# A change to a kernel

A Trainium2 kernel in raw Bass. Each change is traced through the code before it is run; then its result is given, and at the end why.

## The inputs

From the reference program:

~~~python
D_MODEL = 2048
BATCH = 1
SEQ = 512
DEPTH = 1
GRID_W = 64
HEAD_DIM = 128
MIX_WIDTH = D_MODEL
NA_WIDTH = MIX_WIDTH // 2
DA_WIDTH = MIX_WIDTH - NA_WIDTH
NA_HEADS = NA_WIDTH // HEAD_DIM
DA_HEADS = DA_WIDTH // HEAD_DIM
DA_QK_DIM = HEAD_DIM // 2
NA_WIN_ROWS_MAX = 8
NA_WIN_COLS = 16
T5_BUCKETS = 32
T5_MAX_DIST = 128
D_FF = -(-8 * D_MODEL // (3 * 256)) * 256
Q_BLOCK = 128
EPS = 1e-6
PROJ_WIDTH = 3 * NA_WIDTH + 2 * DA_HEADS * 2 * DA_QK_DIM + DA_WIDTH
kernel_name = "hybrid_na_diffattn_adaln_block"
_drawn_inputs = setup_inputs
def setup_inputs(seed: int = 0) -> dict:
    key = jax.random.key(seed)
    ks = jax.random.split(key, 20)
    f32 = jnp.float32
    D = D_MODEL
    nrm = lambda k, shape, s: jax.random.normal(k, shape, f32) * s
    return {
        "x": nrm(ks[0], (BATCH, SEQ, D), 1.0),
        "c": nrm(ks[1], (BATCH, D), 1.0),
        "w_ada": nrm(ks[2], (DEPTH, D, 6 * D), 0.5 * D ** -0.5),
        "b_ada": nrm(ks[3], (DEPTH, 6 * D), 0.01),
        "norm1_g": 1.0 + nrm(ks[4], (DEPTH, D), 0.02),
        "w_in": nrm(ks[5], (DEPTH, D, PROJ_WIDTH), D ** -0.5),
        "na_rpb": nrm(ks[6], (DEPTH, NA_HEADS, 2 * NA_WIN_ROWS_MAX - 1, 2 * NA_WIN_COLS - 1), 0.5),
        "na_out_g": 1.0 + nrm(ks[7], (DEPTH, NA_WIDTH), 0.02),
        "da_lambda": nrm(ks[8], (DEPTH, 4, DA_QK_DIM), 0.1),
        "da_subln_g": 1.0 + nrm(ks[9], (DEPTH, HEAD_DIM), 0.02),
        "t5_table": nrm(ks[10], (T5_BUCKETS, DA_HEADS), 0.5),
        "w_out": nrm(ks[11], (DEPTH, MIX_WIDTH, D), MIX_WIDTH ** -0.5),
        "norm2_g": 1.0 + nrm(ks[12], (DEPTH, D), 0.02),
        "w_gate": nrm(ks[13], (DEPTH, D, D_FF), D ** -0.5),
        "w_up": nrm(ks[14], (DEPTH, D, D_FF), D ** -0.5),
        "w_down": nrm(ks[15], (DEPTH, D_FF, D), D_FF ** -0.5),
        "final_g": 1.0 + nrm(ks[16], (D,), 0.02),
    }
def setup_inputs(seed=0):
    import zlib
    import numpy as np
    out = dict(_drawn_inputs(seed))
    spreads = {}
    factors = {'b_ada': 3.978,
     'norm1_g': 8.0,
     'na_out_g': 8.0,
     'da_lambda': 5.745,
     'da_subln_g': 8.0,
     't5_table': 2.825,
     'norm2_g': 8.0,
     'final_g': 2.906}
    for name, (base, spread) in spreads.items():
        noise = np.random.default_rng([zlib.crc32(name.encode()), seed]).standard_normal(out[name].shape)
        drawn = base * np.exp(spread * noise) if base else spread * noise
        out[name] = __import__('jax').numpy.asarray(drawn.astype(out[name].dtype))
    for name, factor in factors.items():
        out[name] = (out[name] * factor).astype(out[name].dtype)
    return out
~~~

## The kernel

This version passes the check below. Parts that the changes do not touch are left out, as marked.

~~~python
import math
from contextlib import ExitStack
import numpy as np
import concourse.bass as bass
from concourse import mybir
from concourse.alu_op_type import AluOpType as ALU
F32 = mybir.dt.float32
F32R = mybir.dt.float32r
ACT = mybir.ActivationFunctionType
AX = mybir.AxisListType
P = 128
D = 2048
S = 512
KT = D // P
QB = S // P
NH = 16
NAH = 8
GW = 64
WIN = 16
RR, RC = 15, 31
GR = S // GW
TC = GW // QB
SUB = 8
# ... lines 24 to 28 left out
FF = 5632
FT = FF // P
CH = 4
# ... lines 32 to 44 stand in the diff
BIG = 1e30
LAG = 1
BW = 2 * (NAH - 1) * GW
RAW_A, RAW_B = 6, 4
FIRST = 2
KA, KB = 8, 5
# ... lines 51 to 58 left out
MLP0 = WO0 + 2 * KT
STR0 = MLP0 + 4 * NPL
DOWN0 = STR0 + NF * FS
# ... lines 62 to 68 stand in the diff
RAW_OF = {(0, 0): 0, (0, 1): 2, (1, 0): 3, (1, 1): 1}
GRP0 = NH + KT // 2
# ... lines 71 to 76 stand in the diff
    large = 8 + np.floor(2 * np.log2(np.maximum(n, 1) / 8) + 1e-9).astype(int)
    b = np.where(n < 8, n, np.minimum(large, 15))
    return [int(np.argmax(b == t)) for t in range(16)] + [S]
def layer(nc, x, c, w_ada, b_ada, norm1_g, w_first, w_in, rpb, na_g, lam_p, sub_g, t5, w_out, norm2_g, w_gu, w_down,
          final_g, out):
    ctx = ExitStack()
    with ctx:
# ... lines 84 to 87 left out
        def bank(name):
            return ctx.enter_context(nc.psum_tensor(name, [P, S], F32))
        h_at = (nc.sbuf_base + 31) // 32 * 32
        H = sb("H", 2 * KT * S, F32R)
# ... lines 92 to 127 left out
        TW = HALF * HS
# ... lines 129 to 134 left out
        T1, T2, T3 = [form_pair(f"T{i + 1}", overlay + 8 * i * TW) for i in range(3)]
# ... lines 136 to 139 left out
        H_f = nc.alloc_sbuf_tensor_at("H_f", [P, KT * S], F32, offset=h_at + KT * S * 4)
# ... lines 141 to 146 left out
        PT = [[split_att[:, S * (2 * i + w):S * (2 * i + w + 1)] for w in range(2)] for i in range(2)]
# ... lines 148 to 155 left out
        first = [att[:, 1024 * s:1024 * s + 1024] for s in range(8)]
# ... lines 157 to 160 left out
        rpb_d = nc.dram_tensor("rpb_d", [2 * PAD + NAH * RR * RC], F32, kind="Internal")
        t5_d = nc.dram_tensor("t5_d", [NAH, 1024], F32, kind="Internal")
        f_d = nc.dram_tensor("f_d", [FT, P, S], F32, kind="Internal")
        keys_d = nc.dram_tensor("keys_d", [NK, P, S], F32, kind="Internal")
        PS = ctx.enter_context(nc.psum_tensor("PS", [P, 2 * S], F32))
        Pb = [bank("P0"), PS[:, 0:S]]
        Sb = [PS[:, S:2 * S], bank("S1")]
        Tb = [bank("T0"), bank("T1")]
# ... lines 169 to 172 left out
        raw_in = [sem(f"raw_in{i}") for i in range(RAW_A)]
        hi_done, lo_done = sem("hi_done"), sem("lo_done")
# ... lines 175 to 210 left out
        x_new = sem("x_new")
        t_made, h2_hi = sem("t_made"), sem("h2_hi")
        mlp_ready = sem("mlp_ready")
        gated, f_made, f_hi = sem("gated"), sem("f_made"), sem("f_hi")
        t_step, t_hi, t_lo = sem("t_step"), sem("t_hi"), sem("t_lo")
        summed, p1_kept, b_kept, u_made = sem("summed"), sem("p1_kept"), sem("b_kept"), sem("u_made")
        c11_made, c12_made, c2_made, silu_made = sem("c11_made"), sem("c12_made"), sem("c2_made"), sem("silu_made")
        f_stored, f_ready = sem("f_stored"), sem("f_ready")
        f_in = [sem(f"f_in{i}") for i in range(7)]
# ... lines 220 to 228 left out
        def form_parts(slot):
            if slot < 2:
                hi, lo = w_parts(slot)
                return hi.rearrange("p (k c) -> p k c", c=HS), lo.rearrange("p (k c) -> p k c", c=HS)
            c0 = (slot - 3) * 4 * S
            return [h[:, c0:c0 + 4 * S].rearrange("p (k c) -> p k c", c=S)[:, :, HS:S] for h in (H_hi, H_lo)]
        def raw_part(slot):
            return raw[:, slot * PW:slot * PW + PW]
        def raw_form(slot):
            return raw_part(slot).rearrange("p (k c) -> p k c", c=HS)
        def nth(f):
            return f - (NPL - 1)
        def split_no(f, a, shift=0):
            if isinstance(f, int) and f in (NPL, FT) and a == "A11":
                return (STR0 if f == NPL else SD0) + 1
            return NF * f + (STR0 - NF * NPL + SPLIT_NO[a] + shift)
# ... lines 245 to 268 stand in the diff
            return [a[:, (HALF + j) * S:(HALF + j + 2) * S] for a in (H_hi, H_lo, H_f)]
        def down_no(c, i, q):
            return 4 * i + ((DOWN0, PD2)[c] + q)
        def plain_landed(slot, c, i):
# ... lines 273 to 285 stand in the diff
        def landings(slot, group):
            return 16 * group + 16 * (3, 3, 4, 4, 1 - NK, 1 - NK)[slot]
# ... lines 288 to 334 left out
        def _(sp):
# ... lines 336 to 478 left out
            def load_tiles(slot, i, m0, t0, n):
                done = 0
                while done < n:
                    ch, k = divmod(t0 + done, FC)
                    some = min(n - done, FC - k)
                    sp.dma_start(raw[:, slot * PW + done * P:slot * PW + (done + some) * P],
                                 w_down[bass.ds((i + i if t0 == 0 else 2 * i) + (m0 + ch * KT), 1)].rearrange("a p n -> (a p) n")[:, k * P:(k + some) * P])\
# ... lines 486 to 501 stand in the diff
                load_plain(0, 1, *ORDER[q])
            with sp.Fori(2, HALF) as i:
                for q in range(4):
                    sp.wait_ge(lo_done, down_no(0, i, q - 3))
                    load_plain(0, i, *BY_HALF[q])
            for q, slot in enumerate((3, 1, 0, 2)):
                sp.wait_ge(lo_done, SD0 - 3 + q)
# ... lines 509 to 540 left out
        def _(pe):
            def tile(bank, w, j, src_hi, src_lo, k, start, stop):
                wh, wl = w[0][:, j * P:j * P + P], w[1][:, j * P:j * P + P]
# ... lines 544 to 782 left out
            pair(MLP0, Pb, lambda k: pe.wait_ge(mlp_ready, k + 1))
# ... lines 784 to 788 left out
            def column(src, k0, c0, step):
                return [[a[:, (k0 + j) * step + c0:(k0 + j) * step + c0 + HS] for a in src[0:2]] for j in range(HALF)]
# ... lines 791 to 798 stand in the diff
                    opens, closes = part == ("lo" if low_first else "hi"), part == ("hi" if low_first else "lo")
                    for j in range(HALF):
                        w = (wh if part == "hi" else wl)[:, j // 2, (j % 2) * P:(j % 2) * P + P]
                        dst, x = (out, hi_lo(*rhs[j])) if part == "hi" else (out[:, 0, :], rhs[j][0])
                        mm = pe.matmul(dst, w, x, start=start and opens and j == 0, stop=closes and j == HALF - 1,
                                       skip_group_check=reopen)
                mm.then_inc(used, 1)
# ... lines 806 to 830 left out
            def down_pair(c, i, banks, banks_free, where, order=ORDER, f_wait=None):
                for q, (h, b) in enumerate(order):
                    opens, closes = (h, b) not in order[2:], (h, b) in order[2:]
                    if order == BY_TILE:
                        opens, closes = h == 0, h == 1
                    if opens:
# ... lines 837 to 893 stand in the diff
            def split(n, slot, raw_slot, count, cols=PW, slot_free=2):
                act.wait_ge(raw_in[raw_slot], count)
                if slot_free:
                    act.wait_ge(used, n + (1 - slot_free))
                act.activation(w_parts(slot)[0][:, 0:cols], raw[:, raw_slot * PW:raw_slot * PW + cols],
                               ACT.Copy).then_inc(hi_done, 1)
# ... lines 900 to 914 left out
            def take_v4(p, kind):
                if kind == "na":
                    last = NSUB - 1
                    dst, src = key_subs(vT, False), key_subs(Pb[1][:, :], True)
# ... lines 919 to 1119 left out
            def split_out(i, j, slot=None, slot_free=2):
                if j == 4:
                    i, j = i + 1, 0
                split(4 * i + (WO0 + j), j % 2 if slot is None else slot, j, landings(j, i + NH),
                      slot_free=slot_free)
# ... lines 1125 to 1158 left out
            def split_gu(f, j, slot_free=2):
                split(MLP0 + 4 * f + j, j % 2, j, landings(j, f + GRP0), slot_free=slot_free)
            def t_high_half(u):
# ... lines 1162 to 1174 stand in the diff
            for f in range(1, NPL):
                for j in range(1, 4):
# ... lines 1177 to 1181 left out
                act.activation(gate, Pb[0][:, :], ACT.Silu).then_inc(gated, 1)
# ... lines 1183 to 1192 left out
            def keep_11(f):
                act.wait_ge(used, form_no(f, 6))
                act.wait_ge(f_made, f)
                act.activation(gate_a, Pb[0][:, HS:S], ACT.Copy).then_inc(b_kept, 1)
# ... lines 1197 to 1200 left out
            def product_set(f, first=False, last=False):
# ... lines 1202 to 1208 left out
                if last:
                    split_down(0, 0, 0, slot_free=5)
# ... lines 1211 to 1218 stand in the diff
                product_set(f)
            def tile_high(parts):
                act.activation(parts[0], parts[2], ACT.Copy).then_inc(f_hi, 1)
# ... lines 1222 to 1228 stand in the diff
            def b2_high(j):
                f_landed(act, "b2", j)
# ... lines 1231 to 1259 stand in the diff
                t_high_down(2 * i - 4)
                split_down(0, i, 2, BY_HALF)
# ... lines 1262 to 1296 stand in the diff
            down_set(FT, first=True)
# ... lines 1298 to 1310 stand in the diff
                    split_down(1, i, q)
                split_down(1, i + 1, 0)
# ... lines 1313 to 1317 left out
        def _(dve):
            def split(n, slot, raw_slot, cols=PW):
                dve.wait_ge(hi_done, n + 1)
                hi, lo = w_parts(slot)
                dve.tensor_tensor(lo[:, 0:cols], raw[:, raw_slot * PW:raw_slot * PW + cols], hi[:, 0:cols].bitcast(F32),
                                  ALU.subtract).then_inc(lo_done, 1)
# ... lines 1324 to 1329 left out
            def ada(p, form, v):
                u, _ = ada_of(p, form)
# ... lines 1332 to 1751 left out
            def make_t(u):
# ... lines 1753 to 1761 left out
                dve.tensor_tensor(T3[2][:, half], b22, b12, ALU.subtract).then_inc(t_step, 1)
                dve.wait_ge(t_step, s0 + 3)
                dve.tensor_tensor(T2[2][:, half], b22, T1[2][:, half], ALU.add).then_inc(t_step, 1)
                dve.wait_ge(t_step, s0 + 5)
                dve.tensor_tensor(T4[2][:, half], T2[2][:, half], b21, ALU.subtract).then_inc(t_step, 1)
            def t_low(u):
                half = slice(u * HS, u * HS + HS)
# ... lines 1769 to 1777 stand in the diff
            def sum_3(f, shift=0):
                dve.wait_ge(raw_in[2], form_landed(2, f, shift))
                add_raw(0, 0, 2)
            def sum_1(f, shift=0):
                dve.wait_ge(raw_in[3], form_landed(3, f, shift))
                add_raw(2, 2, 3)
            def sum_2(f):
                dve.wait_ge(summed, 4 * f - (4 * NPL - 2))
                add_raw(3, 3, 0)
            def sum_4(f):
                dve.wait_ge(summed, 4 * f - (4 * NPL - 3))
                add_raw(1, 1, 3)
# ... lines 1790 to 1793 left out
            for f in range(1, NPL):
# ... lines 1795 to 1803 left out
                else:
                    split_form(NPL, "A11")
                    sum_3(NPL)
                    sum_1(NPL)
                dve.wait_ge(gated, f + 1)
# ... lines 1809 to 1816 stand in the diff
                dve.tensor_tensor(p1s, Tb[0][:, 0:S], p1s, ALU.subtract).then_inc(u_made, 1)
            def u_2_fold(f):
                dve.wait_ge(u_made, 4 * f - (4 * NPL - 1))
                dve.tensor_tensor(u2, p1s[:, 0:HS], p1s[:, HS:S], ALU.add).then_inc(u_made, 1)
            def u_3a(f, shift=0):
                dve.wait_ge(used, form_no(f, 4, shift))
                dve.wait_ge(u_made, 4 * f - (4 * NPL - 2))
                dve.tensor_tensor(u3, u2, Sb[1][:, 0:HS], ALU.subtract).then_inc(u_made, 1)
            def u_3b(f):
                dve.wait_ge(u_made, 4 * f - (4 * NPL - 3))
                dve.tensor_tensor(u3, u3, Sb[1][:, HS:S], ALU.subtract).then_inc(u_made, 1)
            def c_2(f, shift=0):
# ... lines 1829 to 1836 left out
            def c_11(f):
                dve.wait_ge(b_kept, nth(f))
                dve.tensor_tensor(gate_a, gate_a, Pb[0][:, 0:HS], ALU.add).then_inc(c11_made, 1)
# ... lines 1840 to 1850 left out
            def product_set(f, first=False, last=False):
# ... lines 1852 to 1861 left out
                    f_product(f - 1)
                u_2_fold(f)
# ... lines 1864 to 1870 stand in the diff
                split_form(f, "S4")
# ... lines 1872 to 1878 stand in the diff
                    sum_2(f + 1)
            split_form(NPL, "A22")
# ... lines 1881 to 1884 left out
            def tile_low(parts, n):
                dve.wait_ge(f_hi, n)
# ... lines 1887 to 1899 stand in the diff
                update_x(2 * i + b, bank, 5 * KT, down_no(c, i, q) + 1)
            def make_t_down(u):
# ... lines 1902 to 1904 left out
                dve.tensor_tensor(T1[2][:, half], b11, b12, ALU.subtract).then_inc(t_step, 1)
                dve.tensor_tensor(T3[2][:, half], b22, b12, ALU.subtract).then_inc(t_step, 1)
                dve.wait_ge(t_step, s0 + 1)
                dve.tensor_tensor(T2[2][:, half], b22, T1[2][:, half], ALU.add).then_inc(t_step, 1)
                dve.wait_ge(t_step, s0 + 3)
                dve.tensor_tensor(T4[2][:, half], T2[2][:, half], b21, ALU.subtract).then_inc(t_step, 1)
            def t_low_down(u):
                half = slice(u * HS, u * HS + HS)
                for i, (hi, lo, full) in enumerate((T1, T3, T2, T4)):
# ... lines 1914 to 1940 stand in the diff
            dve.wait_ge(used, down_no(0, 2, 0))
            for i in range(2, 6):
# ... lines 1943 to 1951 left out
                add_down(0, i, 0, BY_HALF)
                add_down(0, i, 1, BY_HALF)
# ... lines 1954 to 1974 stand in the diff
                return dve.scalar_tensor_tensor(xp, part, mod[:, bass.ds(2 * f + (5 * KT - 2 * FT + b), 1)], xp,
                                                ALU.mult, ALU.add)
            def x_11a(f):
                dve.wait_ge(used, form_no(f, 6, SHIFT))
                add_x(x_part(f, 0, 0), Pb[0][:, 0:HS], f, 0).then_inc(b_kept, 1)
            def x_11b(f):
                dve.wait_ge(b_kept, nth(f))
                add_x(x_part(f, 0, 0), Pb[0][:, HS:S], f, 0).then_inc(c11_made, 1)
            def x_12a(f):
                dve.wait_ge(used, form_no(f, 7, SHIFT))
                add_x(x_part(f, 0, 1), Sb[0][:, 0:HS], f, 0).then_inc(c12_made, 1)
            def c_12(f):
                dve.wait_ge(u_made, 4 * f - (4 * NPL - 4))
                dve.wait_ge(x_new, 2 * f + (2 * KT - 2 * FT))
                dve.tensor_tensor(gate_b, Sb[0][:, HS:S], u2, ALU.subtract).then_inc(c12_made, 1)
            def x_12b(f):
                dve.wait_ge(c12_made, 2 * f - (2 * NPL - 2))
                add_x(x_part(f, 0, 1), gate_b, f, 0).then_inc(x_new, 1)
# ... lines 1993 to 2022 stand in the diff
                split_form(f, "S4", SHIFT)
                c_2(f, SHIFT)
# ... lines 2025 to 2028 left out
                x_11b(f)
                if not last:
# ... lines 2031 to 2051 stand in the diff
                    update_x(2 * i + b, banks[b], 5 * KT, down_no(1, i, 2 + b) + 1)
            def plain_pair(i, banks):
                for q in range(1, 4):
# ... lines 2055 to 2072 left out
        def _(pool):
# ... lines 2074 to 2088 left out
            for t in range(16):
                lo, hi = starts[t], starts[t + 1]
# ... lines 2091 to 2160 left out
            with pool.Fori(0, KT - 1) as m:
                pool.wait_ge(x_new, m + 1)
                add_square(m, m + NAH)
            def store_f(f):
                pool.wait_ge(f_made, f + 1)
                pool.dma_start(f_d.ap()[bass.ds(f, 1)].rearrange("a p n -> (a p) n"), ftile).then_inc(f_stored, 16)
# ... lines 2167 to 2204 stand in the diff
            pool.memset(sqacc[:, :], 0.0).then_inc(acc_zero, 1)
            pool.wait_ge(acc_zero, 3)
            with pool.Fori(0, KT - 1) as m:
                pool.wait_ge(x_new, m + (UPDATES * KT + 1))
# ... lines 2209 to 2249 left out
~~~

## The check

Each version is built for the chip and then run in the instruction-level simulator with its race detector on. The run must end, and the outputs must be finite and agree with the reference within bounds. A version can fail by a data race, a semaphore race, a deadlock, NaN or inf, wrong values, a read of memory that it has not written, or a refusal by the build. The simulator fills memory that was never written with NaN and refuses most reads of bytes that still belong to an earlier tile.

## Change 1, to the kernel above

~~~diff
--- before.py
+++ after.py
@@ -32,13 +32,14 @@
 FC = FT // CH
 HALF = KT // 2
 PW = HALF * P
-PH = 7
+PH, LH = 6, HALF
 HS = S // 2
 NPL = 4
 FS = FT - NPL
 NF = 7
-PLAIN0 = (0, FT - 2 * PH)
+PLAIN0, HALVES = (0, FT - 2 * LH), (PH, LH)
 ST0 = 2 * PH
+IN_HALF = 4
 UPDATES = 3
 EPS = 1e-6
 LAM_INIT = 0.8 - 0.6 * math.exp(-0.3 * 0)
@@ -62,7 +63,6 @@
 SHIFT = 4 * HALF
 SD0 = DOWN0 + SHIFT
 PD2 = SD0 + NF * HALF
-PCOLS = PH * P
 ORDER = ((0, 0), (0, 1), (1, 0), (1, 1))
 BY_HALF = ((1, 0), (1, 1), (0, 0), (0, 1))
 BY_TILE = ((0, 0), (1, 0), (0, 1), (1, 1))
@@ -71,6 +71,7 @@
 PAD = 64
 SPLIT_NO = {"A11": 0, "A22": 2, "S3": 3, "S2": 4, "S1": 5, "A12": 6, "S4": 8}
 FORM_SLOT = {"A11": 0, "A22": 1, "S2": 0, "S3": 3, "S1": 4, "A12": 1, "S4": 3}
+FIRST_SLOT = {"A11": 0, "A22": 4, "S2": 1, "S3": 3, "S1": 0, "A12": 4, "S4": 3}
 FORM_RAW = {"A11": 0, "A22": 3, "S2": 3, "S3": 0, "S1": 2, "A12": 1, "S4": 1}
 def bucket_starts():
     n = np.arange(S)
@@ -245,24 +246,26 @@
         def form_no(f, i, shift=0):
             return NF * f + (STR0 - NF * NPL + i + shift)
         LAND = {"T2": T2, "T3": T3, "H": (H_hi, H_lo, H_f), "T1": T1}
-        EARLY = (("T2", 0), ("T2", 1), ("T2", 2), ("T2", 3), ("T3", 0), ("T3", 1), ("T3", 2), ("T3", 3),
-                 ("H", 4), ("H", 5), ("H", 6), ("H", 7), ("T1", 0), ("T1", 1))
-        LATE = tuple(("H", k) for k in (8, 9, 10, 11, 12, 13, 14, 0, 4, 5, 6, 7, 1, 2))
-        MOVED = tuple(j for j in range(2 * PH) if EARLY[j] != LATE[j])
+        EARLY = tuple((name, k) for name, k0 in (("T2", 0), ("T3", 0), ("T1", 0)) for k in range(k0, k0 + 4))
+        LAST = EARLY[0:8] + tuple(("H", k) for k in range(4, 8)) + EARLY[8:12]
+        LATE = tuple(("H", k) for k in range(8, 14)) + tuple(("B12", k) for k in range(IN_HALF)) + (("H", 14), ("H", 15))
         def f_home(where, j):
             name, k = where[j]
-            return [a[:, k * S:k * S + S] for a in LAND[name]]
-        RUNS = [("early", 0, 4), ("early", 4, 8), ("early", 8, 12), ("early", 12, 14),
-                ("late", 0, 4), ("late", 4, 7), ("late", 7, 8), ("late", 12, 14),
-                ("b1", 0, 4), ("b1", 4, 8), ("b2", 0, 4), ("b2", 4, 8),
-                ("last", 0, 4), ("last", 4, 8), ("last", 8, 12), ("last", 12, 14)]
+            if name == "B12":
+                return [a[:, 0:HALF * S].rearrange("p (w k c) -> p w k c", w=2, c=S)[:, :, k, HS:S] for a in LAND["H"]]
+            return [a[:, k * S:k * S + S].rearrange("p (w c) -> p w c", c=HS) for a in LAND[name]]
+        RUNS = [("early", 0, 4), ("early", 4, 8), ("early", 8, 12),
+                ("late", 0, 4), ("late", 4, 6), ("late", 6, 10), ("right", 6, 10), ("late", 10, 12),
+                ("b1", 0, 4), ("b1", 4, 8), ("b2", 6, 8), ("b2", 0, 6),
+                ("last", 0, 4), ("last", 4, 8), ("last", 8, 12), ("last", 12, 16)]
         def f_landed(eng, kind, j):
             r = [k == kind and j0 <= j < j1 for k, j0, j1 in RUNS].index(True)
             eng.wait_ge(f_in[r % 7], 16 * (r // 7 + 1))
+            if kind == "late" and LATE[j][0] == "B12":
+                f_landed(eng, "right", j)
         def ready_no(kind, j):
-            return {"early": 1 + j, "late": 2 * PH + 1 + (MOVED.index(j) if kind == "late" else 0), "b1": 25 + j // 4,
-                    "b2": 27 + j // 2, "last": 31 + j}[kind]
-        assert len(MOVED) == 10
+            return {"early": 1 + j, "late": 2 * PH + 1 + j, "b1": 4 * PH + 1 + j // 4,
+                    "b2": 4 * PH + 3 + (j // 2 + 1) % 4, "last": 4 * PH + 7 + j}[kind]
         def b1_part(j):
             return [a[:, j * S:(j + 4) * S].rearrange("p (k c) -> p k c", c=S)[:, :, 0:HS] for a in (H_hi, H_lo, H_f)]
         def b2_part(j):
@@ -273,13 +276,15 @@
             h = slot % 2
             k0, k2 = (1, 2)[h], (2, 1)[h]
             base = landings(slot, FT - 1 + GRP0)
-            return 16 * k0 * i + (base + 16 * k0) if c == 0 else\
-                 16 * k2 * i + (base + 16 * (k0 * HALF + HALF + k2))
+            return 16 * k0 * i + (base + 16 * k0) if c == 0 else 16 * k2 * i + (base + 16 * (2 * k0 * HALF + k2))
         def form_landed(slot, f, shift):
             if not shift:
                 return landings(slot, f + GRP0)
-            return 16 * f + (landings(slot, FT - 1 + GRP0) + 16 * ((1, 2)[slot % 2] * HALF + 1 - FT))
+            k = (1, 2)[slot % 2]
+            return 16 * k * f + (landings(slot, FT - 1 + GRP0) + 16 * k * (HALF + 1 - FT))
         T_DONE = 6 * HALF
+        def halves(ap):
+            return ap.rearrange("p (w c) -> p w c", w=2)
         def stage(u):
             e = (tail, gf)[u % 2]
             return e[:, 0:2 * S]
@@ -486,16 +491,16 @@
                         .then_inc(raw_in[slot], 16)
                     done += some
             def load_plain(c, i, h, b):
-                load_tiles(RAW_OF[h, b], i, b, PLAIN0[c] + PH * h, PH)
+                load_tiles(RAW_OF[h, b], i, b, PLAIN0[c] + HALVES[c] * h, HALVES[c])
             def load_block(i, slot):
                 load_tiles(slot, i, slot // 2, ST0 + HALF * (slot % 2), HALF)
             sp.wait_ge(lo_done, split_no(FT - 1, "S3"))
             load_plain(0, 0, 0, 0)
             sp.wait_ge(lo_done, split_no(FT - 1, "S1"))
             load_plain(0, 0, 0, 1)
-            sp.wait_ge(summed, 4 * FS)
+            sp.wait_ge(lo_done, split_no(FT - 1, "S4"))
+            f_landed(sp, "early", 4)
             load_plain(0, 0, 1, 0)
-            sp.wait_ge(lo_done, split_no(FT - 1, "S4"))
             load_plain(0, 0, 1, 1)
             for q in range(4):
                 sp.wait_ge(lo_done, down_no(0, 0, q) + 1)
@@ -791,8 +796,8 @@
             Hs = (H_hi, H_lo)
             B11, B21, B22 = column(Hs, 0, 0, S), column(Hs, HALF, 0, S), column(Hs, HALF, HS, S)
             T1c, T2c, T3c, T4c = [column(t, 0, 0, HS) for t in (T1, T2, T3, T4)]
-            def form(f, a, bank, rhs, start=True, reopen=False, low_first=False, shift=0):
-                wh, wl = form_parts(FORM_SLOT[a])
+            def form(f, a, bank, rhs, start=True, reopen=False, low_first=False, shift=0, slots=FORM_SLOT):
+                wh, wl = form_parts(slots[a])
                 out = bank[:, 0:S].rearrange("p (w c) -> p w c", w=2)
                 for part in ("lo", "hi") if low_first else ("hi", "lo"):
                     pe.wait_ge(hi_done if part == "hi" else lo_done, split_no(f, a, shift))
@@ -837,57 +842,60 @@
                         banks_free(b)
                     pe.wait_ge(lo_done, down_no(c, i, q) + 1)
                     wh, wl = w_parts(q % 2)
-                    for j in range(PH):
+                    n = HALVES[c]
+                    for j in range(n):
                         if f_wait and b == 0:
-                            pe.wait_ge(f_ready, ready_no(f_wait, PH * h + j))
+                            pe.wait_ge(f_ready, ready_no(f_wait, n * h + j))
                         hi, lo = wh[:, j * P:j * P + P], wl[:, j * P:j * P + P]
-                        xh, xl, _ = f_home(where, PH * h + j)
-                        pe.matmul(banks[b][:, :], hi, xh, start=opens and j == 0, stop=False)
-                        pe.matmul(banks[b][:, :], hi, xl, start=False, stop=False)
-                        mm = pe.matmul(banks[b][:, :], lo, xh, start=False, stop=closes and j == PH - 1)
+                        xh, xl, _ = f_home(where, n * h + j)
+                        out = halves(banks[b][:, :])
+                        pe.matmul(out, hi, xh, start=opens and j == 0, stop=False)
+                        pe.matmul(out, hi, xl, start=False, stop=False)
+                        mm = pe.matmul(out, lo, xh, start=False, stop=closes and j == n - 1)
                     mm.then_inc(used, 1)
             OM = (Ob, Mb)
             def added(i, count):
                 return lambda b: pe.wait_ge(x_new, 2 * i + (count - 3 + b))
             down_pair(0, 0, OM, lambda b: pe.wait_ge(u_made, 4 * FS - 3), EARLY, f_wait="early")
             down_pair(0, 1, Tb, lambda b: pe.wait_ge(u_made, 4 * FS - 3), EARLY, BY_HALF)
-            pe.wait_ge(f_ready, 2 * PH + len(MOVED))
+            pe.wait_ge(f_ready, 4 * PH)
             with pe.Fori(1, HALF // 2) as j:
                 down_pair(0, 2 * j, OM, added(2 * j, KT), LATE, BY_HALF)
                 down_pair(0, 2 * j + 1, Tb, added(2 * j + 1, KT), LATE, BY_HALF)
             def down_set(f, first=False):
+                slots = FIRST_SLOT if first else FORM_SLOT
                 pe.wait_ge(c11_made, nth(f) - 1)
                 if first:
                     pe.wait_ge(f_ready, ready_no("b1", 4))
-                form(f, "A11", Pb[0], B11, reopen=True, shift=SHIFT)
+                form(f, "A11", Pb[0], B11, reopen=True, shift=SHIFT, slots=slots)
                 pe.wait_ge(c2_made, 2 * f - 2 * NPL)
                 if first:
                     pe.wait_ge(t_lo, 8 * HALF)
-                form(f, "A22", Pb[1], T4c, shift=SHIFT)
+                form(f, "A22", Pb[1], T4c, shift=SHIFT, slots=slots)
                 pe.wait_ge(u_made, 4 * f - (4 * NPL + 3))
                 if first:
                     pe.wait_ge(x_new, 2 * KT)
-                form(f, "S2", Tb[0], T2c, shift=SHIFT)
+                form(f, "S2", Tb[0], T2c, shift=SHIFT, slots=slots)
                 pe.wait_ge(u_made, 4 * f - 4 * NPL)
-                form(f, "S3", Sb[1], T3c, shift=SHIFT)
+                form(f, "S3", Sb[1], T3c, shift=SHIFT, slots=slots)
                 pe.wait_ge(c12_made, 2 * f - 2 * NPL)
-                form(f, "S1", Sb[0], T1c, reopen=True, shift=SHIFT)
+                form(f, "S1", Sb[0], T1c, reopen=True, shift=SHIFT, slots=slots)
                 pe.wait_ge(p1_kept, nth(f))
                 if first:
-                    pe.wait_ge(f_ready, ready_no("b2", 6))
-                form(f, "A12", Pb[0], B21, start=False, reopen=True, low_first=True, shift=SHIFT)
+                    pe.wait_ge(f_ready, ready_no("b2", 4))
+                form(f, "A12", Pb[0], B21, start=False, reopen=True, low_first=True, shift=SHIFT, slots=slots)
                 pe.wait_ge(c2_made, 2 * f - (2 * NPL - 2))
-                form(f, "S4", Sb[0], B22, start=False, reopen=True, shift=SHIFT)
+                form(f, "S4", Sb[0], B22, start=False, reopen=True, shift=SHIFT, slots=slots)
             down_set(FT, True)
             with pe.Fori(FT + 1, FT + HALF) as f:
                 down_set(f)
-            down_pair(1, 0, OM, lambda b: pe.wait_ge(x_new, 2 * KT + 2 * HALF - 2), EARLY, f_wait="last")
-            down_pair(1, 1, Tb, lambda b: pe.wait_ge(x_new, 3 * KT), EARLY)
+            down_pair(1, 0, OM, lambda b: pe.wait_ge(x_new, 2 * KT + 2 * HALF - 2), LAST, f_wait="last")
+            down_pair(1, 1, Tb, lambda b: pe.wait_ge(x_new, 3 * KT), LAST)
             with pe.Fori(1, HALF // 2 - 1) as j:
-                down_pair(1, 2 * j, OM, added(2 * j, 3 * KT), EARLY)
-                down_pair(1, 2 * j + 1, Tb, added(2 * j + 1, 3 * KT), EARLY)
-            down_pair(1, HALF - 2, OM, added(HALF - 2, 3 * KT), EARLY)
-            down_pair(1, HALF - 1, Tb, added(HALF - 1, 3 * KT), EARLY, BY_TILE)
+                down_pair(1, 2 * j, OM, added(2 * j, 3 * KT), LAST)
+                down_pair(1, 2 * j + 1, Tb, added(2 * j + 1, 3 * KT), LAST)
+            down_pair(1, HALF - 2, OM, added(HALF - 2, 3 * KT), LAST)
+            down_pair(1, HALF - 1, Tb, added(HALF - 1, 3 * KT), LAST, BY_TILE)
             token_sum(2)
         @block.scalar
         def _(act):
@@ -1162,13 +1170,13 @@
                 for i, t in enumerate((T1, T3, T2, T4)):
                     act.wait_ge(t_step, 6 * u + 3 + i)
                     act.activation(t[0][:, u * HS:u * HS + HS], t[2][:, u * HS:u * HS + HS], ACT.Copy).then_inc(t_hi, 1)
-            def split_form(f, a, what, value, free):
+            def split_form(f, a, what, value, free, slots=FORM_SLOT):
                 act.wait_ge(what, value)
                 act.wait_ge(used, free)
-                act.activation(form_parts(FORM_SLOT[a])[0], raw_form(FORM_RAW[a]), ACT.Copy).then_inc(hi_done, 1)
-            def split_loaded(f, a, free, shift=0):
+                act.activation(form_parts(slots[a])[0], raw_form(FORM_RAW[a]), ACT.Copy).then_inc(hi_done, 1)
+            def split_loaded(f, a, free, shift=0, slots=FORM_SLOT):
                 slot = FORM_RAW[a]
-                split_form(f, a, raw_in[slot], form_landed(slot, f, shift), free)
+                split_form(f, a, raw_in[slot], form_landed(slot, f, shift), free, slots)
             split_gu(1, 0, 4)
             act.wait_ge(used, MLP0 + 3)
             act.activation(gate, Pb[0][:, :], ACT.Silu).then_inc(gated, 1)
@@ -1211,8 +1219,8 @@
                 else:
                     split_loaded(f + 1, "A11", form_no(f, 3))
                 split_form(f, "S4", summed, 4 * f + (4 - 4 * NPL), form_no(f, 4))
-                keep_11(f)
                 if not last:
+                    keep_11(f)
                     split_loaded(f + 1, "A22", form_no(f, 6))
             product_set(NPL, True)
             with act.Fori(NPL + 1, FT - 1) as f:
@@ -1222,7 +1230,7 @@
             def f_high(kind, *js):
                 for j in js:
                     f_landed(act, kind, j)
-                    tile_high(f_home(LATE if kind == "late" else EARLY, j))
+                    tile_high(f_home({"early": EARLY, "late": LATE, "last": LAST}[kind], j))
             def b1_high(j):
                 f_landed(act, "b1", j)
                 tile_high(b1_part(j))
@@ -1231,29 +1239,30 @@
                 tile_high(b2_part(j))
             def split_down(c, i, q, order=ORDER, slot_free=2):
                 slot = RAW_OF[order[q]]
-                split(down_no(c, i, q), q % 2, slot, plain_landed(slot, c, i), PCOLS, slot_free)
+                split(down_no(c, i, q), q % 2, slot, plain_landed(slot, c, i), HALVES[c] * P, slot_free)
             def t_high_down(u):
                 for i, t in enumerate((T1, T3, T2, T4)):
                     act.wait_ge(t_step, T_DONE + 4 * u + 1 + i)
                     act.activation(t[0][:, u * HS:u * HS + HS], t[2][:, u * HS:u * HS + HS], ACT.Copy).then_inc(t_hi, 1)
             product_set(FT - 1, last=True)
-            f_high("early", 0, 1)
+            f_high("early", 0, 1, 2)
             split_down(0, 0, 1, slot_free=3)
-            f_high("early", 2, 3, 4, 5)
+            f_high("early", 3, 4, 5)
+            keep_11(FT - 1)
             silu(FT - 1)
             f_high("early", 6, 7)
             split_down(0, 0, 2)
-            f_high("early", 8, 9, 10)
+            f_high("early", 8, 9, 10, 11)
             split_down(0, 0, 3)
-            f_high("early", 11, 12, 13)
+            f_high("late", 0, 1)
             split_down(0, 1, 0, BY_HALF)
-            f_high("late", 0, 1, 2, 3)
+            f_high("late", 2, 3)
             split_down(0, 1, 1, BY_HALF)
             f_high("late", 4, 5, 6)
             split_down(0, 1, 2, BY_HALF)
-            f_high("late", 7, 12)
+            f_high("late", 7, 8, 9)
             split_down(0, 1, 3, BY_HALF)
-            f_high("late", 13)
+            f_high("late", 10, 11)
             split_down(0, 2, 0, BY_HALF)
             for i in range(2, 6):
                 split_down(0, i, 1, BY_HALF)
@@ -1262,35 +1271,45 @@
                 split_down(0, i, 3, BY_HALF)
                 t_high_down(2 * i - 3)
                 split_down(0, i + 1, 0, BY_HALF)
-            for q in range(1, 4):
-                split_down(0, HALF - 2, q, BY_HALF)
+            split_down(0, HALF - 2, 1, BY_HALF)
+            split_down(0, HALF - 2, 2, BY_HALF)
+            b1_high(0)
+            split_down(0, HALF - 2, 3, BY_HALF)
+            b1_high(4)
             for q in range(4):
                 split_down(0, HALF - 1, q, BY_HALF)
-            b1_high(0)
-            split_loaded(FT, "A11", SD0 - 1, SHIFT)
-            b1_high(4)
-            split_loaded(FT, "A22", SD0, SHIFT)
+            split_loaded(FT, "A11", SD0 - 1, SHIFT, FIRST_SLOT)
+            split_loaded(FT, "A22", SD0 - 2, SHIFT, FIRST_SLOT)
+            b2_high(6)
             def keep_p1_down(f):
                 act.wait_ge(used, form_no(f, 1, SHIFT))
                 act.wait_ge(c12_made, 2 * f - 2 * NPL)
                 act.activation(p1s, Pb[0][:, 0:S], ACT.Copy).then_inc(p1_kept, 1)
             def down_set(f, first=False, last=False):
-                split_form(f, "S3", summed, 4 * f + (1 - 4 * NPL), form_no(f, 0, SHIFT))
-                split_form(f, "S2", summed, 4 * f + (3 - 4 * NPL), form_no(f, 1, SHIFT))
+                free = {"S3": 0, "S2": 1, "S1": 0, "A12": 2, "A11": 3}
+                slots = FORM_SLOT
+                if first:
+                    free = {"S3": -1, "S2": 0, "S1": 1, "A12": 2, "A11": 5}
+                    slots = FIRST_SLOT
+                split_form(f, "S3", summed, 4 * f + (1 - 4 * NPL), form_no(f, free["S3"], SHIFT), slots)
+                split_form(f, "S2", summed, 4 * f + (3 - 4 * NPL), form_no(f, free["S2"], SHIFT), slots)
                 if first:
                     b2_high(0)
-                    b2_high(2)
-                split_form(f, "S1", summed, 4 * f + (2 - 4 * NPL), form_no(f, 0, SHIFT))
+                split_form(f, "S1", summed, 4 * f + (2 - 4 * NPL), form_no(f, free["S1"], SHIFT), slots)
                 keep_p1_down(f)
                 if first:
+                    b2_high(2)
+                split_loaded(f, "A12", form_no(f, free["A12"], SHIFT), SHIFT, slots)
+                if first:
                     b2_high(4)
-                split_loaded(f, "A12", form_no(f, 2, SHIFT), SHIFT)
-                if first:
-                    b2_high(6)
+                    split_form(f, "S4", summed, 4 * f + (4 - 4 * NPL), form_no(f, 4, SHIFT), slots)
+                    split_loaded(f + 1, "A11", form_no(f, free["A11"], SHIFT), SHIFT)
+                    split_loaded(f + 1, "A22", form_no(f, 6, SHIFT), SHIFT)
+                    return
                 if last:
                     split_down(1, 0, 0, slot_free=5)
                 else:
-                    split_loaded(f + 1, "A11", form_no(f, 3, SHIFT), SHIFT)
+                    split_loaded(f + 1, "A11", form_no(f, free["A11"], SHIFT), SHIFT)
                 split_form(f, "S4", summed, 4 * f + (4 - 4 * NPL), form_no(f, 4, SHIFT))
                 if not last:
                     split_loaded(f + 1, "A22", form_no(f, 6, SHIFT), SHIFT)
@@ -1298,13 +1317,13 @@
             with act.Fori(FT + 1, FT + HALF - 1) as f:
                 down_set(f)
             down_set(FT + HALF - 1, last=True)
-            f_high("last", 0, 1)
+            f_high("last", 0, 1, 2)
             split_down(1, 0, 1, slot_free=3)
-            f_high("last", 2, 3, 4, 5, 6, 7)
+            f_high("last", 3, 4, 5, 6, 7)
             split_down(1, 0, 2)
-            f_high("last", 8, 9, 10)
+            f_high("last", 8, 9, 10, 11)
             split_down(1, 0, 3)
-            f_high("last", 11, 12, 13)
+            f_high("last", 12, 13, 14, 15)
             split_down(1, 1, 0)
             with act.Fori(1, HALF - 1) as i:
                 for q in range(1, 4):
@@ -1769,9 +1788,9 @@
                 for i, (hi, lo, full) in enumerate((T1, T3, T2, T4)):
                     dve.wait_ge(t_hi, 4 * u + i + 1)
                     dve.tensor_tensor(lo[:, half], full[:, half], hi[:, half].bitcast(F32), ALU.subtract).then_inc(t_lo, 1)
-            def split_form(f, a, shift=0):
+            def split_form(f, a, shift=0, slots=FORM_SLOT):
                 dve.wait_ge(hi_done, split_no(f, a, shift))
-                hi, lo = form_parts(FORM_SLOT[a])
+                hi, lo = form_parts(slots[a])
                 dve.tensor_tensor(lo, raw_form(FORM_RAW[a]), hi.bitcast(F32), ALU.subtract).then_inc(lo_done, 1)
             def add_raw(dst, a, b):
                 dve.tensor_tensor(raw_part(dst), raw_part(a), raw_part(b), ALU.add).then_inc(summed, 1)
@@ -1809,8 +1828,6 @@
                 dve.wait_ge(used, MLP0 + 4 * f + 4)
                 dve.wait_ge(f_stored, 16 * f)
                 dve.tensor_tensor(ftile, gate, Pb[1][:, :], ALU.mult).then_inc(f_made, 1)
-            def halves(ap):
-                return ap.rearrange("p (w c) -> p w c", w=2)
             def u_2(f, shift=0):
                 dve.wait_ge(used, form_no(f, 3, shift))
                 dve.wait_ge(p1_kept, nth(f))
@@ -1864,7 +1881,7 @@
                 sum_4(f)
                 u_3a(f)
                 if last:
-                    split(DOWN0 - 1, 0, 0, PCOLS)
+                    split(DOWN0 - 1, 0, 0, PH * P)
                 else:
                     split_form(f + 1, "A11")
                 u_3b(f)
@@ -1872,7 +1889,7 @@
                 c_2(f)
                 if not last:
                     sum_3(f + 1)
-                c_11(f)
+                    c_11(f)
                 if not last:
                     sum_1(f + 1)
                     split_form(f + 1, "A22")
@@ -1887,13 +1904,13 @@
                 dve.tensor_tensor(parts[1], parts[2], parts[0].bitcast(F32), ALU.subtract).then_inc(f_ready, 1)
             def f_low(kind, *js):
                 for j in js:
-                    tile_low(f_home(LATE if kind == "late" else EARLY, j), ready_no(kind, j))
+                    tile_low(f_home({"early": EARLY, "late": LATE, "last": LAST}[kind], j), ready_no(kind, j))
             def b1_low(j):
                 tile_low(b1_part(j), ready_no("b1", j))
             def b2_low(j):
                 tile_low(b2_part(j), ready_no("b2", j))
             def split_down(c, i, q, order=ORDER):
-                split(down_no(c, i, q), q % 2, RAW_OF[order[q]], PCOLS)
+                split(down_no(c, i, q), q % 2, RAW_OF[order[q]], HALVES[c] * P)
             def add_down(c, i, b, order=ORDER):
                 q = max(n for n in range(4) if order[n][1] == b)
                 bank = Tb[b] if isinstance(i, int) and i % 2 else (Ob, Mb)[b]
@@ -1914,27 +1931,28 @@
                     dve.wait_ge(t_hi, 4 * (HALF + u) + i + 1)
                     dve.tensor_tensor(lo[:, half], full[:, half], hi[:, half].bitcast(F32), ALU.subtract).then_inc(t_lo, 1)
             product_set(FT - 1, last=True)
-            f_low("early", 0, 1)
+            f_low("early", 0, 1, 2)
             split_down(0, 0, 1)
-            f_low("early", 2, 3, 4, 5)
+            f_low("early", 3, 4, 5)
+            c_11(FT - 1)
             c_12a(FT - 1)
             c_12b(FT - 1)
             f_low("early", 6, 7)
             f_product(FT - 1)
             split_down(0, 0, 2)
-            f_low("early", 8, 9, 10)
+            f_low("early", 8, 9, 10, 11)
             split_down(0, 0, 3)
-            f_low("early", 11, 12, 13)
+            f_low("late", 0, 1)
             split_down(0, 1, 0, BY_HALF)
             add_down(0, 0, 0)
             add_down(0, 0, 1)
-            f_low("late", 0, 1, 2, 3)
+            f_low("late", 2, 3)
             split_down(0, 1, 1, BY_HALF)
             f_low("late", 4, 5, 6)
             split_down(0, 1, 2, BY_HALF)
-            f_low("late", 7, 12)
+            f_low("late", 7, 8, 9)
             split_down(0, 1, 3, BY_HALF)
-            f_low("late", 13)
+            f_low("late", 10, 11)
             split_down(0, 2, 0, BY_HALF)
             add_down(0, 1, 0, BY_HALF)
             add_down(0, 1, 1, BY_HALF)
@@ -1954,21 +1972,22 @@
             split_down(0, HALF - 2, 1, BY_HALF)
             t_low_down(HALF - 1)
             split_down(0, HALF - 2, 2, BY_HALF)
+            b1_low(0)
             split_down(0, HALF - 2, 3, BY_HALF)
+            b1_low(4)
             split_down(0, HALF - 1, 0, BY_HALF)
             add_down(0, HALF - 2, 0, BY_HALF)
             add_down(0, HALF - 2, 1, BY_HALF)
             for q in range(1, 4):
                 split_down(0, HALF - 1, q, BY_HALF)
-            b1_low(0)
             add_down(0, HALF - 1, 0, BY_HALF)
-            split_form(FT, "A11", SHIFT)
-            b1_low(4)
+            split_form(FT, "A11", SHIFT, FIRST_SLOT)
             sum_3(FT, SHIFT)
+            split_form(FT, "A22", SHIFT, FIRST_SLOT)
             sum_1(FT, SHIFT)
+            sum_2(FT)
             add_down(0, HALF - 1, 1, BY_HALF)
-            split_form(FT, "A22", SHIFT)
-            sum_2(FT)
+            b2_low(6)
             def x_part(f, b, half):
                 return X[:, bass.ds(f * (2 * S) + (b * S + half * HS - 2 * FT * S), HS)]
             def add_x(xp, part, f, b):
@@ -1993,30 +2012,43 @@
             def x_2(f):
                 dve.wait_ge(c2_made, 2 * f - (2 * NPL - 2))
                 add_x(X[:, bass.ds(f * (2 * S) + (S - 2 * FT * S), S)], ftile, f, 1).then_inc(x_new, 1)
-            def down_set(f, first=False, last=False):
+            def first_set(f):
+                split_form(f, "S3", SHIFT, FIRST_SLOT)
+                split_form(f, "S2", SHIFT, FIRST_SLOT)
+                b2_low(0)
+                split_form(f, "S1", SHIFT, FIRST_SLOT)
+                b2_low(2)
+                split_form(f, "A12", SHIFT, FIRST_SLOT)
+                b2_low(4)
+                u_2(f, SHIFT)
+                u_2_fold(f)
+                sum_4(f)
+                u_3a(f, SHIFT)
+                u_3b(f)
+                c_2(f, SHIFT)
+                split_form(f, "S4", SHIFT, FIRST_SLOT)
+                split_form(f + 1, "A11", SHIFT)
+                sum_3(f + 1, SHIFT)
+                split_form(f + 1, "A22", SHIFT)
+                x_11a(f)
+                x_2(f)
+                x_11b(f)
+                sum_1(f + 1, SHIFT)
+                sum_2(f + 1)
+            def down_set(f, last=False):
                 split_form(f, "S3", SHIFT)
-                if not first:
-                    x_12a(f - 1)
+                x_12a(f - 1)
                 split_form(f, "S2", SHIFT)
-                if first:
-                    b2_low(0)
-                    b2_low(2)
                 split_form(f, "S1", SHIFT)
-                if first:
-                    b2_low(4)
-                else:
-                    c_12(f - 1)
+                c_12(f - 1)
                 split_form(f, "A12", SHIFT)
-                if first:
-                    b2_low(6)
                 u_2(f, SHIFT)
-                if not first:
-                    x_12b(f - 1)
+                x_12b(f - 1)
                 u_2_fold(f)
                 sum_4(f)
                 u_3a(f, SHIFT)
                 if last:
-                    split(PD2 - 1, 0, 0, PCOLS)
+                    split(PD2 - 1, 0, 0, LH * P)
                 else:
                     split_form(f + 1, "A11", SHIFT)
                 u_3b(f)
@@ -2031,21 +2063,20 @@
                     sum_1(f + 1, SHIFT)
                     split_form(f + 1, "A22", SHIFT)
                     sum_2(f + 1)
-            down_set(FT, first=True)
+            first_set(FT)
             with dve.Fori(FT + 1, FT + HALF - 1) as f:
                 down_set(f)
             down_set(FT + HALF - 1, last=True)
-            f_low("last", 0, 1)
+            f_low("last", 0, 1, 2)
             split_down(1, 0, 1)
-            f_low("last", 2, 3, 4, 5)
+            f_low("last", 3, 4, 5, 6, 7)
             x_12a(FT + HALF - 1)
             c_12(FT + HALF - 1)
-            f_low("last", 6, 7)
+            split_down(1, 0, 2)
+            f_low("last", 8, 9, 10, 11)
             x_12b(FT + HALF - 1)
-            split_down(1, 0, 2)
-            f_low("last", 8, 9, 10)
             split_down(1, 0, 3)
-            f_low("last", 11, 12, 13)
+            f_low("last", 12, 13, 14, 15)
             def rest(i, banks):
                 split_down(1, i + 1, 0)
                 for b in range(2):
@@ -2167,38 +2198,43 @@
             def load_f(r, n_used):
                 kind, j0, j1 = RUNS[r]
                 n = j1 - j0
-                t0 = {"early": 0, "late": 0, "b1": ST0, "b2": ST0 + HALF, "last": PLAIN0[1]}[kind] + j0
+                t0 = {"early": 0, "late": 0, "right": 0, "b1": ST0, "b2": ST0 + HALF, "last": PLAIN0[1]}[kind] + j0
                 pool.wait_ge(used, n_used)
                 pool.wait_ge(f_stored, 16 * (t0 + n))
                 src = f_d.ap()[t0:t0 + n].rearrange("t p n -> p t n")
-                if kind in ("b1", "b2"):
-                    k = j0 + (HALF if kind == "b2" else 0)
-                    land, width = H_f[:, k * S:(k + n) * S], HS if kind == "b1" else S
+                if kind == "b1":
+                    land, src = H_f[:, j0 * S:j1 * S].rearrange("p (t n) -> p t n", n=S)[:, :, 0:HS], src[:, :, 0:HS]
+                elif kind == "b2":
+                    land = H_f[:, (HALF + j0) * S:(HALF + j1) * S].rearrange("p (t n) -> p t n", n=S)
                 else:
-                    name, k = (LATE if kind == "late" else EARLY)[j0]
-                    land, width = LAND[name][2][:, k * S:(k + n) * S], S
-                pool.dma_start(land.rearrange("p (t n) -> p t n", n=S)[:, :, 0:width], src[:, :, 0:width])\
-                    .then_inc(f_in[r % 7], 16)
+                    name, k = {"early": EARLY, "late": LATE, "right": LATE, "last": LAST}[kind][j0]
+                    if name == "B12":
+                        w = kind == "right"
+                        land = H_f[:, w * n * S:(w + 1) * n * S].rearrange("p (t n) -> p t n", n=S)[:, :, HS:S]
+                        src = src[:, :, w * HS:(w + 1) * HS]
+                    else:
+                        land = LAND[name][2][:, k * S:(k + n) * S].rearrange("p (t n) -> p t n", n=S)
+                pool.dma_start(land, src).then_inc(f_in[r % 7], 16)
             def load_stage(u):
                 if u >= 2:
                     pool.wait_ge(t_step, T_DONE + 4 * (u - 1))
                 src = f_d.ap()[ST0 + u:ST0 + u + HALF + 1:HALF].rearrange("t p n -> p t n")
                 pool.dma_start(stage(u).rearrange("p (t n) -> p t n", n=S), src).then_inc(e_in[u % 2], 16)
-            with pool.Fori(0, FT - 1) as f:
+            with pool.Fori(0, FT - 2) as f:
                 store_f(f)
-            for r, n in enumerate((DOWN0 - 4, DOWN0 - 3, DOWN0 - 2, DOWN0 - 2)):
-                load_f(r, n)
+            load_f(0, DOWN0 - 4)
+            load_f(1, DOWN0 - 3)
+            store_f(FT - 2)
+            load_f(2, DOWN0 - 2)
             store_f(FT - 1)
-            for r in range(4, 8):
+            for r in range(3, 10):
                 load_f(r, DOWN0)
             pool.wait_ge(x_new, KT + 1)
             pool.wait_ge(f_stored, 16 * FT)
             for u in range(HALF):
                 load_stage(u)
-            for r in (8, 9):
-                load_f(r, down_no(0, HALF - 1, 1) + 1)
-            for r in (10, 11):
-                load_f(r, SD0)
+            load_f(10, SD0 - 2)
+            load_f(11, SD0)
             for r, n in enumerate((PD2 - 4, PD2 - 3, PD2 - 2, PD2 - 2)):
                 load_f(12 + r, n)
             pool.wait_ge(x_new, 3 * KT + 1)
~~~

### Trace

1. The diff in order.
 - Constants: `PH` 7 to 6, `LH`=8, `PLAIN0`=(0, 28), `HALVES`=(6, 8), `ST0`=12, `IN_HALF`=4; `PCOLS` removed.
 - `FIRST_SLOT` is added for the weights of the first down set.
 - `EARLY`, `LAST`, `LATE`, `f_home`, `RUNS`, `f_landed` and `ready_no` are rewritten. Homes are T2, T3, T1, H and the new "B12", the right column halves of H tiles 0..7.
 - `plain_landed` and `form_landed` (raw_in counts).
 - SP: waits before the loads of (1,0) and (1,1).
 - PE: `form` takes slots, `down_pair` uses 3-D patterns, f_ready waits change.
 - ACT: `keep_11(FT-1)` moved; new order of splits; `b2_high(6)` before the rest.
 - DVE: `c_11(FT-1)` moved, `first_set` added.
 - Pool: `load_f` and its order.

2. Tile cover. FT=44. Plain for c=0 is tiles 0..11; the form covers `ST0`=12 to 27, which is 2*HALF=16 tiles; plain for c=1 is 28..43. The sum is 44. With LH=8, `load_tiles` takes 8 tiles from 28 or 36 and splits at chunks of FC=11: 28 is ch 2 k 6, 5 tiles, then 33 at ch 3 k 0, 3 tiles, so two DMAs; 36 is ch 3 k 3, 8 tiles, one DMA. For c=0, 0..5 is one DMA, and 6..11 is 5 then 1, two. For c=1 the half with two DMAs is h=0.

3. `plain_landed`: RAW_OF (0,0):0, (0,1):2, (1,0):3, (1,1):1. h=slot%2 is 0 for slots 0, 2 and 1 for slots 1, 3. c=0: k0=(1,2)[h], right. Blocks: `load_block(i, slot)` with t0=12+8*(slot%2). Tiles 12..19 give ch 1 k 1, 8 tiles, one DMA; tiles 20..27 give ch 1 k 9, 2 tiles, then 6, two DMAs. So odd slots take 2, matching k=(1,2)[slot%2]. `form_landed` at f=FT: landings + 16k(HALF+1), that is 8 plain passes plus one block. c=1 at i=0: base + 16(2*k0*8 + k2), with k2=2 for h=0. All agree.

4. `load_tiles` row index `(i + i if t0 == 0 else 2*i) + (m0 + ch*KT)` is 2i+m0+ch*16 either way. Raw slots hold PW=8 tiles, so LH=8 fits exactly.

5. Ready counts. Early 1..12; late 12+1+j gives 13..24; b1 4*PH+1=25, 26; b2 27+(j//2+1)%4: j=6 gives 27, j=0 28, j=2 29, j=4 30; last 31+j. ACT order: early 0..11, late 0..11, b1 0, b1 4, b2 6, b2 0, 2, 4, last 0..15. DVE order is the same. Each f_hi increments once per part. The counts agree. PE waits `f_ready` 24 before LATE, `ready_no("b1",4)`=26 for B11, `ready_no("b2",4)`=30 before A12. B22 comes later and is covered.

6. RUNS numbering: 0,1,2 early; 3 late0-4; 4 late4-6; 5 late6-10; 6 right; 7 late10-12; 8,9 b1; 10 b2(6,8); 11 b2(0,6); 12..15 last. f_in[r%7]: run 7 on f_in[0] expects 32. Run 7 is issued after `used`≥DOWN0, while run 0 was waited long before? The issue of run 7 does not wait for run 0's completion. The waiter for run 0 is ACT at `f_high("early",0)`. PE's DOWN0 count follows from nothing less than the pair's first piece, form (0,0) of `down_pair(0,0)` if used is DOWN0+1; used≥DOWN0 means all forms done, not the early tile. Could run 7's +16 mix with run 0's partial? In the old code run 7 was also a late load, issued at `used`≥DOWN0. ACT's wait for run 0 at 16 may still be pending in principle. In order: early 0 needs run 0, with ACT then `keep_11(FT-1)`. PE's last forms are A12 and S4 of f=43. S4's hi is split by ACT in product_set(last), before early 0. So `used`=DOWN0 does not by itself prove that ACT has waited for run 0. However, the SP now waits `f_landed(sp, "early", 4)` which is run 1.

7. Does Pool prove it another way? Between runs 0 and 7, Pool runs `store_f(FT-1)`, which waits `f_made`≥44. The product on DVE is `f_product(FT-1)`, after `f_low("early", 6, 7)`, and f_low waits on `f_hi`, so early tiles 0..7 were split by ACT after runs 0 and 1 were waited on. Thus run 7 follows run 0's waits. Run 8 on f_in[1] follows likewise; SP's wait on run 1, however, is on a different engine. SP waits `f_in[1]`≥16, and run 8 raises it to 32; is SP's wait ordered before run 8's increment? Run 8 is issued by Pool in `range(3, 10)`, after `f_made`≥44 and `used`≥DOWN0.

8. SP's wait sits after `lo_done`≥split_no(FT-1,"S4") and `load_plain(0,0,0,1)`, before loading (1,0). Nothing in Pool up to run 8 follows from SP passing it: DVE's `f_product` precedes `split_down(0,0,2)`, which is the first consumer of the (1,0) load. So run 8's increments could reach f_in[1] while SP's wait is formally outstanding. That wait is for 16; run 1's 16 are already observed by ACT before, so run 8 can only add above a value already ≥16. Whether the detector treats a late waiter beside a later increment as a race is the question: a wait "that different increments can meet" requires that run 8 could fill it; since run 1 is complete before run 8 starts, the value cannot be met early. But also run 8's increment is not ordered with SP's wait.

9. Do runs 3..9 have further waits? Each waits `used`≥DOWN0 and `f_stored`≥16*(t0+n); for b1 t0+n=20. No wait on anything SP-derived. Old code issued runs 8, 9 only after `down_no(0, HALF-1, 1)+1`, far after SP loads; the new code issues run 8 early. But is writing b1 then legal? b1 lands in H_f tiles 0..7, columns 0:HS, the f32 B11. The forms at up to DOWN0 read H_hi/H_lo only; H_f lies on the bytes of H_lo, which are dead there once those forms are done. B12 takes columns HS:S of the same tiles, disjoint. The split writes H_hi of B11 on ACT and H_lo of B11 on DVE after down pairs begin, fine.

10. H hazards: form slots 3 and up live at c0=(slot-3)*4*S, columns HS:S of H_hi/H_lo tiles 0..3 for slot 3 and 4..7 for slot 4. LATE "B12" with the w split: view (w k c), tile k and 4+k, columns HS:S, so it occupies exactly the two form slots. Written at late 6..9, after `down_pair(0,0)` began; slots 3 and 4 were last read by forms through S4 (slot 3). `split_down(0,0,3)` on ACT waits `used`≥down_no(0,0,1)+... for reuse, so forms are done. In the first set, "A22" uses slot 4 and overwrites B12 hi tiles 4..7, whose readers are LATE down pairs: free is SD0-2. LATE with BY_HALF order runs h=1 first, tiles 6..11, then h=0, tiles 0..5. The last h=1 piece is piece 2 of 4, so used = SD0-2. B12 is 6..9, in h=1. Correct. S3 (slot 3): form_no(FT,-1,SHIFT)=SD0-1, fine.

11. Slots 0 and 1: A11 slot 0 free SD0-1 (piece q=2 used parts 0), S2 slot 1 free SD0, S1 slot 0 free after A11 form_no 1, A12 slot 4 after A22 at 2, next A11 in slot 0 after S1 at 5, S4 slot 3 after S3 at 4. Next A22 in slot 1 after S2, free 6. Right.

12. b2 home H tiles 8..15. LATE uses H 8..13 in h=0 and 14, 15 at j=10, 11 in h=1. Run 10 (tiles 14, 15) waits SD0-2; run 11 SD0. Right.

13. EARLY T1 tiles 0..3: run 2 waits `used`≥DOWN0-2, past S1 as form 5, as before. LAST uses H 4..7 at j=8..11, waited PD2-2, after A12/B21? LAST H tiles 4..7 are B11/B12 rows; A11 is form 0, slot 4 S1 is form 4, done. T1 at PD2-2 likewise.

14. Raw: `sum_1(FT)` is issued after splitting A22 (raw 3), adding raw 2 and 3 into raw 2. A22's hi read by ACT precedes. `sum_2` writes raw 3 after. Sound. In `first_set`, `sum_3(f+1)` writes raw 0 after A11 is split; `split_form(f+1,"A22")` precedes `sum_2`. Order on ACT: S4, A11, A22; DVE: S4, A11, A22. Matches.

15. `c_11(FT-1)` waits b_kept from `keep_11` on ACT, placed after early 5 on both; `gate_a` feeds silu afterwards. No cycle: keep_11 needs form 6 and `f_made`≥43.

16. SP's wait of step 8 stays: run 8 raises f_in[1] with no chain from SP's wait. Run 1's increment is ordered first, so the value is monotone past 16, and no clear occurs; a satisfied ≥ wait is stable.

17. Forecast: counts, slots and homes close. The riskiest new access is B12 under the form slots, closed by `split_loaded(FT, "A22", SD0 - 2, ...)`. The remaining doubt is the unordered SP wait on f_in[1] against run 8, which cannot be met early because `f_made`≥44 follows run 1. A pass is the likelier outcome.

Verdict before the run: it passes the check (chance of passing: 66 in 100).

### Result

The version failed with a semaphore race.

~~~text
SemaphoreRace: Pool (I-10344) increments semaphore 235:f_in2 from 16 to 32 and is not ordered after Activation (I-6991)'s wait for it >= 16, which can be met by Pool (I-10321) (incremented it to 16) and also by this update: on hardware the wait may pass after either.
~~~

## Trying a fix

The message says run 9's increment of `f_in2`, 16 to 32, may satisfy the Activation wait for 16, which counts run 2's. `RUNS` gives `f_in[2]` to run 2 (early 8 to 11) and run 9 (b1 4 to 7). `for r in range(3, 10):` set this off: run 9 now waits only for `used` at `DOWN0` and older stores. `store_f(FT - 1)` proves early 0 to 7, because `f_product(FT - 1)` follows `f_low("early", 6, 7)`; early 8 to 11 come later. So runs 7 and 8 are covered and run 9 is not. A repair can order run 9 after those waits. PE's piece 2 of `down_pair(0, 0, ...)` waits for early 6 to 11, so `used` at `down_no(0, 0, 2) + 1` suffices. Runs 10 to 15 already wait later.

~~~diff
--- before.py
+++ after.py
@@ -2228,6 +2228,7 @@
             load_f(2, DOWN0 - 2)
             store_f(FT - 1)
-            for r in range(3, 10):
+            for r in range(3, 9):
                 load_f(r, DOWN0)
+            load_f(9, down_no(0, 0, 2) + 1)
             pool.wait_ge(x_new, KT + 1)
             pool.wait_ge(f_stored, 16 * FT)
~~~

`used` at that count implies `f_ready` 12, hence `f_hi` past early 11, hence every Activation wait on run 2. Piece 2 needs no load from run 9 on, and runs 3 to 8 are issued first, so no cycle appears; the `x_new` wait that follows on Pool already demands the same piece. SP's wait on `f_in[1]` stays safe, because run 8 follows run 1's increment. The main risk is a second fault in the reordered first down set. Chance of passing: 77 in 100.

The patched version passed the check.

The pass confirms the cause and shows no second fault; the patched version was not run on a chip. The patch cures the fault: run 9's increment now follows Activation's waits on run 2. It waits for a whole piece where `f_hi` at 12 would do, and gives up overlap of run 9's load with the first three down pieces. The forecast's remark on the `x_new` wait rests on the left-out `update_x`.

## Why change 1 failed

The rule for DMA increments and a `>=` wait, as here: an increment that the wait did not count must be ordered after that wait, or after the increments that the wait counted. Run 9 had neither. Before the change it waited for `down_no(0, HALF-1, 1) + 1`, far later.

A chip could be harmed: the Trainium skill's DMA page says two in-flight DMAs sharing a semaphore can satisfy the count before the first has landed, so Activation could split stale T1 bytes.

The trace in hindsight. Step 7 stopped short. It found that `f_made`≥44 implies early tiles 0..7 and added "Run 8 on f_in[1] follows likewise", both true of Activation's waits; run 9 on `f_in[2]` was never tested, although step 6 had listed runs 8 and 9 as b1 and step 9 named `used` and `f_stored` as the waits of runs 3..9. Its "early tiles 0..7" already shows that the proof ends before run 2, which holds tiles 8..11. Step 9's "for b1 t0+n=20" holds for run 9 only; for run 8 the sum is 16, a slip that does not bear on the fault.

Step 17 was wrong to name SP's wait on `f_in[1]` as the remaining doubt. Run 8's increment is not ordered after that wait, but it is ordered after run 1's increment, which is enough, as step 16 argued. The patched version leaves that wait as it was and passes.

To carry over. When a change issues a DMA earlier on a semaphore shared in rotation, check for each reuse, one run at a time, that the new increment is ordered after each wait on the previous run of that semaphore, or after the increments which that wait counted; a proof for some runs does not extend to the next.
